# A change to a kernel

A Trainium2 kernel in raw Bass. Each change is traced through the code before it is run; then its result is given, and at the end why.

## The inputs

From the reference program:

~~~python
D_MODEL = 1024
BATCH = 1
SEQ = 128
DEPTH = 2
DEC_BATCH = 1
DEC_SEQ = 256
PAST_LEN = 128
GRID_W = 64
N_EVEN = (DEPTH + 1) // 2
N_ODD = DEPTH // 2
CHUNK = 128
Q_BLOCK = 128
RET_HEADS = 4
RET_DK = 128
RET_DV = 128
ML_HEADS = 4
ML_DK = 128
ML_DV = 128
GQA_HEADS = 8
GQA_KV_HEADS = 2
GQA_HD = 64
DIFF_HEADS = 4
DIFF_DH = 64
ROPE_THETA = 10000.0
PEER_HEADS = 8
N_KEYS = 128
N_EXPERTS = N_KEYS * N_KEYS
PK_DIM = 256
PK_TOPK = 16
PEER_BLOCK = 128
N_MOD = 6
ALPHA = (2 * DEPTH) ** 0.25
BETA = (8 * DEPTH) ** -0.25
LN_EPS = 1e-5
RMS_EPS = 1e-6
EVEN_WIDTHS = (RET_HEADS * RET_DK, RET_HEADS * RET_DK, RET_HEADS * RET_DV, RET_HEADS * RET_DV,
               ML_HEADS * ML_DK, ML_HEADS * ML_DK, ML_HEADS * ML_DV, ML_HEADS * ML_DV, 4 * ML_HEADS)
EVEN_IN = sum(EVEN_WIDTHS)
EVEN_MIX = RET_HEADS * RET_DV + ML_HEADS * ML_DV
ODD_IN = sum(ODD_WIDTHS)
ODD_MIX = GQA_HEADS * GQA_HD + DIFF_HEADS * 2 * DIFF_DH
~~~

The reference program's inputs, by name, type and shape:

~~~text
x_prompt: float32 [1, 128, 1024]
x_sample: float32 [1, 256, 1024]
state_ret: float32 [1, 1, 2, 4, 128, 128]
state_mlstm_C: float32 [1, 1, 2, 4, 128, 128]
state_mlstm_n: float32 [1, 1, 2, 4, 128]
state_mlstm_m: float32 [1, 1, 2, 4]
cache_gqa_k: float32 [1, 1, 128, 2, 64]
cache_gqa_v: float32 [1, 1, 128, 2, 64]
cache_diff_k: float32 [1, 1, 128, 4, 2, 64]
cache_diff_v: float32 [1, 1, 128, 4, 128]
c: float32 [1, 1024]
c_ctx: float32 [1024]
ada_w: float32 [2, 1024, 6144]
ada_b: float32 [2, 6144]
ln_g: float32 [2, 2, 1024]
ln_b: float32 [2, 2, 1024]
even_w_in: float32 [1, 1024, 4112]
even_b_gate: float32 [1, 16]
ret_decay_logit: float32 [1, 2, 4]
ret_gn_g: float32 [1, 512]
ml_gn_g: float32 [1, 512]
even_w_out: float32 [1, 1024, 1024]
odd_w_in: float32 [1, 1024, 2304]
q_norm_g: float32 [1, 64]
k_norm_g: float32 [1, 64]
diff_lambda: float32 [1, 4, 64]
diff_subln_g: float32 [1, 128]
odd_w_out: float32 [1, 1024, 1024]
peer_w_q: float32 [2, 1024, 2048]
peer_sub_keys: float32 [2, 2, 128, 128]
peer_u: float32 [2, 16384, 1024]
peer_v: float32 [2, 16384, 1024]
~~~

## The kernel

This version passes the check below. Parts that the changes do not touch are left out, as marked.

~~~python
from contextlib import ExitStack
import math
import numpy as np
import concourse.bass as bass
from concourse import mybir
from concourse.alu_op_type import AluOpType as ALU
F32 = mybir.dt.float32
F32R = mybir.dt.float32r
BF16 = mybir.dt.bfloat16
F16 = mybir.dt.float16
U32 = mybir.dt.uint32
ACT = mybir.ActivationFunctionType
AX = mybir.AxisListType.X
P = 128
D = 1024
KB = D // P
TT = 3
# ... lines 18 to 26 left out
N_KEYS = 128
CH = 512
EVEN_CH = 256
JC = 4
# ... lines 31 to 58 left out
def build(nc, I, O):
# ... lines 60 to 62 left out
    def renew_semaphores(*keep):
        nc.clear_and_free_semaphores([x for x in taken_sems if all(x is not k for k in keep)])
# ... lines 65 to 77 left out
    with top:
# ... lines 79 to 122 left out
        def even_project(first_ada, HT, HH, HL, W, w_in, QKT, RV, RG, MVA, MO, LI, FF, RT, rows, KR, MHR, MLR):
# ... lines 124 to 128 left out
            with ExitStack() as st:
# ... lines 130 to 184 left out
                xt_done, xt_taken, mod_made, ht_made, h_split = (
                    sem(st, n) for n in ("x_turned", "x_taken", "first_mod_made", "ht_made", "h_split"))
# ... lines 187 to 546 left out
                def _(dve):
                    def low_part(n):
                        dve.wait_ge(w_hi, n + 1)
                        dve.tensor_tensor(WL[:, n % PARTS], W[:, n % SLOTS], WH[:, n % PARTS].bitcast(F32), ALU.subtract).then_inc(w_lo, 1)
# ... lines 551 to 616 left out
                    def mix_low(t):
                        dve.wait_ge(mix_ready, t + 1)
                        dve.wait_ge(mix_hi, t + 1)
                        dve.tensor_tensor(MLR[:, t, :, :], PG[:, :].rearrange("p (k l) -> p k l", k=H),
                                          MHR[:, :, t * P:(t + 1) * P].bitcast(F32), ALU.subtract).then_inc(mix_taken, 1)
                    def take_columns():
# ... lines 623 to 627 left out
                        for j, (t, d) in enumerate(KINDS[2:]):
                            m = MC[:, d * H:(d + 1) * H, t, :]
                            dve.tensor_tensor(WOLD[:, j, :], m[:, :, 1], m[:, :, 0], ALU.subtract).then_inc(win_sub, 1)
                        for n, (t, d) in enumerate(KINDS):
                            dve.tensor_tensor(WIN[:, n, :], COL[:, 0, t, 32 * d:32 * d + H], MC[:, d * H:(d + 1) * H, t, 0],
                                              ALU.subtract).then_inc(win_sub, 1)
# ... lines 634 to 655 left out
                    for g in range(PAIRS):
# ... lines 657 to 661 left out
                        for kb in (2 * g, 2 * g + 1):
                            dve.wait_ge(ht_made, kb + 1)
                            v.seq(dve.tensor_copy(HH[:, kb, :], HT[:, kb, :]))
                            dve.tensor_tensor(HL[:, kb, :], HT[:, kb, :], HH[:, kb, :].bitcast(F32), ALU.subtract).then_inc(h_split, 1)
# ... lines 666 to 716 left out
        def fold_norm(dve, v, l, first, n):
            sc, sh = (MOD[:, l, (first + i) * KB:(first + i + 1) * KB, :] for i in (1, 0))
            g, b = (LNC[:, i, n, :].unsqueeze(2).broadcast_to([P, KB, 2]) for i in range(2))
            v.mark(dve.tensor_tensor(FOLD[:, 0, :, :], sc, g, ALU.mult))
            v.seq(dve.tensor_tensor(FOLD[:, 1, :, :], sc, b, ALU.mult))
            v.seq(dve.tensor_tensor(FOLD[:, 1, :, :], FOLD[:, 1, :, :], sh, ALU.add))
        def norm_apply(act, t, S, root_in, root_out, scaled, normed):
            act.wait_ge(root_in, t + 1)
            act.activation(S[2][:, t, 2:3], S[2][:, t, 2:3], ACT.Sqrt).then_inc(root_out, 1)
            act.wait_ge(scaled, t + 1)
            for half in range(2):
                x = X[:, t, half * CH:(half + 1) * CH]
                act.activation(x, x, ACT.Identity, scale=S[2][:, t, 2:3], bias=S[2][:, t, 3:4]).then_inc(normed, 1)
        def turn_tile(pe, PO, t, normed, turned):
            for half in range(2):
                pe.wait_ge(normed, 2 * t + half + 1)
                for kb in range(4):
                    at = (4 * half + kb) * P
                    mm = pe.transpose(PO[:, t, half, kb * P:(kb + 1) * P], X[:, t, at:at + P], ident)
                mm.then_inc(turned, 1)
        def fold_tile(act, PO, HT, t, turned, taken, halves=1):
            c = COND[t]
            for half in range(halves):
                act.wait_ge(turned, 2 * t + half + 1)
                for kb in range(4):
                    ins = act.activation(HT[:, t, 4 * half + kb, :], PO[:, t, half, kb * P:(kb + 1) * P], ACT.Identity,
                                         scale=FOLD[:, 0, 4 * half + kb, c:c + 1], bias=FOLD[:, 1, 4 * half + kb, c:c + 1])
            ins.then_inc(taken, 1)
        def split_tile(dve, v, PO, HT, HH, HL, t, turned, taken):
            at, c = slice(t * P, (t + 1) * P), COND[t]
            dve.wait_ge(turned, 2 * t + 2)
            for kb in range(4, KB):
                v.mark(dve.tensor_scalar(HT[:, t, kb, :], PO[:, t, 1, (kb - 4) * P:(kb - 3) * P], FOLD[:, 0, kb, c:c + 1],
# ... lines 750 to 753 left out
            v.seq(dve.tensor_tensor(HL[:, :, at], HT[:, t, :, :], HH[:, :, at].bitcast(F32), ALU.subtract))
        def high_tile(act, HT, HH, t, taken, h_hi):
            act.wait_ge(taken, t + 1)
            act.activation(HH[:, :, t * P:(t + 1) * P], HT[:, t, :, :], ACT.Copy).then_inc(h_hi, 1)
        def low_tile(dve, HT, HH, HL, t, h_hi, h_lo):
            at = slice(t * P, (t + 1) * P)
            dve.wait_ge(h_hi, t + 1)
            dve.tensor_tensor(HL[:, :, at], HT[:, t, :, :], HH[:, :, at].bitcast(F32), ALU.subtract).then_inc(h_lo, 1)
# ... lines 762 to 771 left out
        def fold_high_tile(dve, v, PO, HT, HH, t, turned, taken, h_hi):
            at, c = slice(t * P, (t + 1) * P), COND[t]
            dve.wait_ge(turned, 2 * t + 2)
            for kb in range(4, KB):
                v.mark(dve.tensor_scalar(HT[:, t, kb, :], PO[:, t, 1, (kb - 4) * P:(kb - 3) * P], FOLD[:, 0, kb, c:c + 1],
# ... lines 777 to 779 left out
            dve.tensor_copy(HH[:, :, at], HT[:, t, :, :]).then_inc(h_hi, 1)
        def norm_half(dve, v, f, t, half, S, stay=False):
            at = slice(half * CH, (half + 1) * CH)
            x = X[:, t, at]
            to = f if stay else x
            v.seq(dve.tensor_tensor(f, f, GATE[:, COND[t], at], ALU.mult))
            v.seq(dve.scalar_tensor_tensor(to, x, ALPHA, f, ALU.mult, ALU.add))
            v.seq(dve.bn_stats(S[1][:, half, :], to))
        def norm_root(dve, v, t, S, root_in):
            v.seq(dve.bn_aggr(S[2][:, t, 0:2], S[1][:, :, :].rearrange("p a b -> p (a b)")))
            dve.tensor_scalar_add(S[2][:, t, 2:3], S[2][:, t, 1:2], LN_EPS).then_inc(root_in, 1)
        def norm_scale(dve, v, t, S, root_out, scaled):
            dve.wait_ge(root_out, t + 1)
            v.seq(dve.reciprocal(S[2][:, t, 2:3], S[2][:, t, 2:3]))
            dve.tensor_scalar(S[2][:, t, 3:4], S[2][:, t, 0:1], S[2][:, t, 2:3], -1.0, ALU.mult, ALU.mult).then_inc(scaled, 1)
            dve.wait_ge(scaled, t + 1)
# ... lines 796 to 804 left out
        def out_project_even(MIX, MH, MHR, MLR, WHA, WHB, W, w_at, l, HH, HL, ahead, behind, follow):
            WQ, wq_in, WQH, U, u_in, UH, PH_, PQ = follow
            with ExitStack() as st:
                first_w, h_hi, h_hi_last, h_lo, f_half = (
                    sem(st, n) for n in ("first_w_ready", "h_hi_ready", "h_hi_last_ready", "h_lo_ready", "f_half_done"))
                S = norm_tiles(st)
                at = -(-nc.sbuf_base // 32) * 32
                HT = sb(st, "next_ht", [P, TT, KB, P])
# ... lines 813 to 822 left out
                normed, x_turned, x_taken, scaled = (sem(st, n) for n in ("normed", "x_turned", "x_taken", "scaled"))
                (row_in, v_step, root_in, root_out, hr_in, hr_out, mix_ready, turned, mix_hi, taken, w_hi, w_lo, ret_first, ret_done, f_done) = (
                    sem(st, n) for n in ("rows_in", "v_step", "root_in", "root_out", "hr_in", "hr_out", "mix_ready", "turned", "mix_hi_ready",
                                         "taken", "w_hi_ready", "w_lo_ready", "ret_first_done", "ret_done", "f_done"))
# ... lines 827 to 838 left out
                def _(pe):
# ... lines 840 to 872 left out
                    for t in range(TT):
                        pe.wait_ge(taken, t + 1)
                        for n in range(2):
                            for k in range(H, KB):
                                mm = products(t, n, k)
                                if t == TT - 1 and n == 0 and k == H + 1:
                                    turn_tile(pe, PF, 0, normed, x_turned)
                            if n == 0:
                                mm.then_inc(f_half, 1)
                        mm.then_inc(f_done, 1)
                        if t == 0:
                            turn_mix(2)
                    for t in range(1, TT):
                        turn_tile(pe, PF, t, normed, x_turned)
                    pe.wait_ge(first_w, 4)
                    pe.wait_ge(h_hi, 2)
# ... lines 889 to 892 left out
                def _(act):
# ... lines 894 to 925 left out
                    norm_apply(act, 0, S, root_in, root_out, scaled, normed)
                    fold_tile(act, PF, HT, 0, x_turned, x_taken, 2)
                    norm_apply(act, 1, S, root_in, root_out, scaled, normed)
                    high_tile(act, HT, HH, 0, x_taken, h_hi)
                    fold_tile(act, PF, HT, 1, x_turned, x_taken, 2)
                    norm_apply(act, 2, S, root_in, root_out, scaled, normed)
                    high_tile(act, HT, HH, 1, x_taken, h_hi)
                    fold_tile(act, PF, HT, 2, x_turned, x_taken)
                    act.wait_ge(h_hi, 2)
                    act.wait_ge(first_w, 4)
                @block.vector
                def _(dve):
                    v = Steps(dve, v_step)
                    def w_low(p):
# ... lines 940 to 942 left out
                        dve.tensor_tensor(WL[:, n, k:k + 2, :], W[:, n, k:k + 2, :], high(n, k, 2).bitcast(F32), ALU.subtract).then_inc(w_lo, 1)
                    def head_norm(t):
# ... lines 945 to 954 left out
                        for h in range(H):
                            m = MIX[:, t, h, :]
                            v.mark(dve.tensor_scalar(m, m, HM[:, a + h, 0:1], HR[:, a + h:a + h + 1], ALU.subtract, ALU.mult))
# ... lines 958 to 961 left out
                    def mix_low(t):
                        dve.wait_ge(mix_hi, t + 1)
                        dve.tensor_tensor(ML[:, t, 0:H, :], PT[:, t % 2, :].rearrange("p (k l) -> p k l", k=H),
                                          MH[:, :, t * P:(t + 1) * P].bitcast(F32), ALU.subtract).then_inc(taken, 1)
# ... lines 966 to 978 left out
                    fold_norm(dve, v, l, 3, 2 * l)
                    mix_low(2)
                    for t in range(TT):
                        for half in range(2):
                            dve.wait_ge((f_half, f_done)[half], t + 1)
                            norm_half(dve, v, PF[:, t, half, :], t, half, S)
                        norm_root(dve, v, t, S, root_in)
                        norm_scale(dve, v, t, S, root_out, scaled)
                    low_tile(dve, HT, HH, HL, 0, h_hi, h_lo)
                    fold_high_tile(dve, v, PF, HT, HH, TT - 1, x_turned, x_taken, h_hi_last)
                    low_tile(dve, HT, HH, HL, 1, h_hi, h_lo)
                    at = slice((TT - 1) * P, TT * P)
                    dve.wait_ge(h_hi_last, 1)
                    dve.tensor_tensor(HL[:, :, at], HT[:, TT - 1, :, :], HH[:, :, at].bitcast(F32), ALU.subtract).then_inc(h_lo, 1)
                    dve.wait_ge(h_lo, TT)
        def out_project_split(MIX, MH, W, w_at, w_in, l, HH, HL, ahead, behind, follow):
            WQ, wq_in, WQH, U, u_in, UH, PH_, PQ = follow
            with ExitStack() as st:
                first_w, h_hi, h_hi_last, h_lo, f_half = (
                    sem(st, n) for n in ("first_w_ready", "h_hi_ready", "h_hi_last_ready", "h_lo_ready", "f_half_done"))
                S = norm_tiles(st)
                at = -(-nc.sbuf_base // 32) * 32
                HT = sb(st, "next_ht", [P, TT, KB, P])
# ... lines 1002 to 1008 left out
                normed, x_turned, x_taken, scaled = (sem(st, n) for n in ("normed", "x_turned", "x_taken", "scaled"))
                (v_step, root_in, root_out, turned, mix_hi, taken, w_hi, w_lo, f_done) = (
                    sem(st, n) for n in ("v_step", "root_in", "root_out", "turned", "mix_hi_ready", "taken", "w_hi_ready", "w_lo_ready",
                                         "f_done"))
# ... lines 1013 to 1025 left out
                def _(pe):
# ... lines 1027 to 1057 left out
                    for t in range(TT):
                        for half in range(2):
# ... lines 1060 to 1065 left out
                            if half == 1:
                                mm.then_inc(f_half, 1)
                            if t + 1 < TT:
                                turn_mix(2 * t + 2 + half)
                    for t in range(TT):
                        for k in range(KB):
                            mm = products(t, 1, k)
                            if t == TT - 1 and k == 3:
                                turn_tile(pe, PF, 0, normed, x_turned)
                        mm.then_inc(f_done, 1)
                    for t in range(1, TT):
                        turn_tile(pe, PF, t, normed, x_turned)
                    pe.wait_ge(first_w, 4)
                    pe.wait_ge(h_hi, 2)
# ... lines 1080 to 1083 left out
                def _(act):
                    def w_high(p):
# ... lines 1086 to 1088 left out
                        if p == 6:
                            act.wait_ge(f_half, TT)
# ... lines 1091 to 1116 left out
                    norm_apply(act, 0, S, root_in, root_out, scaled, normed)
                    fold_tile(act, PF, HT, 0, x_turned, x_taken, 2)
                    norm_apply(act, 1, S, root_in, root_out, scaled, normed)
                    high_tile(act, HT, HH, 0, x_taken, h_hi)
                    fold_tile(act, PF, HT, 1, x_turned, x_taken, 2)
                    norm_apply(act, 2, S, root_in, root_out, scaled, normed)
                    high_tile(act, HT, HH, 1, x_taken, h_hi)
                    fold_tile(act, PF, HT, 2, x_turned, x_taken)
                    act.wait_ge(h_hi, 2)
                    act.wait_ge(first_w, 4)
                @block.vector
                def _(dve):
                    v = Steps(dve, v_step)
                    def w_low(p):
                        n, k = divmod(2 * p, KB)
                        dve.wait_ge(w_hi, p + 1)
                        dve.tensor_tensor(low(n, k, 2), W[:, n, k:k + 2, :], high(n, k, 2).bitcast(F32), ALU.subtract).then_inc(w_lo, 1)
                    def mix_low(n):
                        t, half = divmod(n, 2)
                        dve.wait_ge(mix_hi, n + 1)
                        dve.tensor_tensor(ML[:, t, 4 * half:4 * half + 4, :], PT[:, n % 2, :].rearrange("p (k l) -> p k l", k=4),
                                          MH[:, 4 * half:4 * half + 4, t * P:(t + 1) * P].bitcast(F32), ALU.subtract).then_inc(taken, 1)
# ... lines 1139 to 1152 left out
                    fold_norm(dve, v, l, 3, 2 * l)
                    for t in range(TT):
                        for half in range(2):
                            dve.wait_ge((f_half, f_done)[half], t + 1)
                            norm_half(dve, v, PF[:, t, half, :], t, half, S)
                        norm_root(dve, v, t, S, root_in)
                        norm_scale(dve, v, t, S, root_out, scaled)
                    low_tile(dve, HT, HH, HL, 0, h_hi, h_lo)
                    fold_high_tile(dve, v, PF, HT, HH, TT - 1, x_turned, x_taken, h_hi_last)
                    low_tile(dve, HT, HH, HL, 1, h_hi, h_lo)
                    at = slice((TT - 1) * P, TT * P)
                    dve.wait_ge(h_hi_last, 1)
                    dve.tensor_tensor(HL[:, :, at], HT[:, TT - 1, :, :], HH[:, :, at].bitcast(F32), ALU.subtract).then_inc(h_lo, 1)
# ... lines 1166 to 1189 left out
        def peer_front(l, M, shared, rows, ada):
            (HH, HL, U, UH, UL, HG, V0, W0, PH_, HD, u_in, uh, ul, h_done, g_done, w0_in, WQ, KEY, wq_in, key_in, hg_out, WQH, PQ) = shared
            PICK0, IDIG, IDXV, IDXG, ACT0 = rows
            with ExitStack() as st:
# ... lines 1194 to 1196 left out
                for name, shape, dt in (("mod_rows", [P, 2, 256], F32), ("mod_pick", [P, 32], F32), ("q_t", [P, 2, T], F32), ("scores", [P, 2, TT, N_KEYS], F32), ("scores_rest", [P, TT, N_KEYS], F32),
# ... lines 1198 to 1202 left out
                    if name.startswith("mod") and ada is None:
# ... lines 1204 to 1212 left out
                (QT, S, SR, V, IX, IB, CA, CB, TV, TP, EQ, GS, SUM, IO) = (take[n] for n in (
# ... lines 1214 to 1238 left out
                if ada is not None:
# ... lines 1240 to 1258 left out
                def _(sp):
# ... lines 1260 to 1262 left out
                    def u_load(c):
                        sp.wait_ge(ul, JC * (c - 1))
# ... lines 1265 to 1271 left out
                    if ada is not None:
# ... lines 1273 to 1277 left out
                    for n in range(EARLY):
# ... lines 1279 to 1284 left out
                        if ada is not None and n < SEL_N:
# ... lines 1286 to 1294 left out
                    sp.dma_start(W0, WD[:, :, EARLY:EARLY + JC, :].rearrange("p g j t -> p g (j t)")).then_inc(w0_in, 16)
                    spill(EARLY // 4 - 1)
                @block.gpsimd
                def _(pool):
                    restore_x(pool, LN, ln_in, x_step, x_back)
                    if ada is not None:
# ... lines 1301 to 1304 left out
                def _(pe):
# ... lines 1306 to 1379 left out
                    for b in range(SEL_N):
                        query(b)
                        if ada is not None:
# ... lines 1383 to 1390 left out
                        if ada is not None:
                            for g in range(parts_by(b - 2) if b >= 2 else 0, parts_by(b - 1) if b else 0):
                                mod_turn(g)
                        if b or ada is None:
                            hidden(b)
                    scores(SEL_N - 1)
                    if ada is not None:
# ... lines 1398 to 1400 left out
                    for t, few in enumerate(TAIL_N):
# ... lines 1402 to 1404 left out
                        if t < TT:
                            if t == 0:
                                pe.wait_ge(s_taken, SEL_N)
                            if t == 0 and ada is not None:
# ... lines 1409 to 1422 left out
                def _(act):
# ... lines 1424 to 1433 left out
                    def score_rows(b):
# ... lines 1435 to 1437 left out
                        act.activation(S[:, b % 2, :, :], PS[:, 0:T].rearrange("p (t k) -> p t k", t=TT), ACT.Copy).then_inc(s_taken, 1)
                    def high_part(n):
                        if n % JC == 0:
                            act.wait_ge(u_in[n // JC % 2], 16 * (n // (2 * JC) + 1))
                        act.activation(UH[:, n % 2, :], U[n // JC % 2][:, n % JC, :], ACT.Copy).then_inc(uh, 1)
# ... lines 1443 to 1473 left out
                    for b in range(SEL_N):
# ... lines 1475 to 1480 left out
                        if ada is not None:
# ... lines 1482 to 1508 left out
                def _(dve):
                    v = Steps(dve, v_step)
                    def query_low(b):
                        dve.wait_ge(qh, b + 1)
                        dve.tensor_tensor(WQL[:, b % 2], WQ[:, b // 2 % 2, :, b % 2 * P:b % 2 * P + P], WQH[:, b % 2].bitcast(F32),
                                          ALU.subtract).then_inc(ql, 1)
                    def low_part(n):
                        dve.wait_ge(uh, n + 1)
                        dve.tensor_tensor(UL[:, n % 2, :], U[n // JC % 2][:, n % JC, :], UH[:, n % 2, :].bitcast(F32),
                                          ALU.subtract).then_inc(ul, 1)
# ... lines 1519 to 1533 left out
                    def select_keys(b):
                        dve.wait_ge(s_taken, b + 1)
                        top16([(S[:, b % 2, t, :], SR[:, t, :], V[:, t, b, :], IX[:, t, b, :]) for t in range(TT)])
# ... lines 1537 to 1554 left out
                    def digit_pairs():
                        v.mark(dve.scalar_tensor_tensor(DF[:, 0, :], DI[:, 2, :], -12.0, DI[:, 0, :], ALU.add, ALU.subtract))
                        v.mark(dve.tensor_tensor(DF[:, 1, :], DI[:, 3, :], DI[:, 1, :], ALU.subtract))
# ... lines 1558 to 1578 left out
                    def softmax_in():
                        v.seq(dve.tensor_copy(SUM[:, :], TV[:, :, :, 0].rearrange("p t h -> p (t h)")))
                        tv = TV[:, :, :, :].rearrange("p t h k -> p (t h) k")
                        dve.tensor_tensor(tv, tv, SUM[:, :].unsqueeze(2).broadcast_to([P, TT * PH, TOPK]), ALU.subtract).then_inc(e_in, 1)
# ... lines 1583 to 1590 left out
                    def split_gate(t):
# ... lines 1592 to 1594 left out
                        v.seq(dve.tensor_tensor(GR[:, :, :], GD[:, at, :], G1[:, at, :], ALU.subtract))
# ... lines 1596 to 1626 left out
                    if ada is not None:
# ... lines 1628 to 1654 left out
                    if ada is not None:
# ... lines 1656 to 1695 left out
        def peer_experts(l, M, shared, rows, out, behind, follow):
            (HH, HL, U, UH, UL, HG, V0, W0, PH_, HD, u_in, uh, ul, h_done, g_done, w0_in, WQ, KEY, wq_in, key_in, hg_out, WQH, PQ) = shared
            PICK0, IDIG, IDXV, IDXG, ACT0 = rows
            with ExitStack() as st:
                V1 = M.at("v_slot1", M.phase + 4096, [P, JC, D])
                W1 = M.at("w_ring1", M.phase + 20480, [P, TD // TG, JC * TG])
                VH, VL = (M.at(n, M.phase + o, [P, 3, D], F32R) for n, o in (("v_hi", 24576), ("v_lo", 36864)))
                AH, AL = (M.at(n, M.phase + o, [P, 3, TD], F32R) for n, o in (("act_hi", 49152), ("act_lo", 52224)))
                HV = M.at("hidden_in", M.phase + 55296, [P, 2, JC, TD])
                WE = M.at("early_gates", M.phase + 4096, [P, 2, TD // TG, JC * TG])
                SDW = M.at("act_columns", M.phase + 67584, [P, 4, 4, 63])
                S = (None, M.at("ln_stats", M.phase + 71616, [P, 2, 6]), M.at("ln_moments", M.phase + 71680, [P, TT, 4]))
# ... lines 1708 to 1712 left out
                LATE = N_KEYS - JC
                VHX, VLX = (M.at(n, o, [P, JC, D], F32R) for n, o in (("v_hi_late", M.u), ("v_lo_late", M.u + 16384)))
                AHX, ALX = (M.at(n, o, [P, JC, TD], F32R) for n, o in (("act_hi_late", 0), ("act_lo_late", M.u + 32768)))
                HT = M.at("next_ht", M.phase, [P, TT, KB, P])
                if out is None:
                    NHH, NHL, OW, ow_in, OWH, OWL, Z = follow
                    ow_hi, ow_lo, h_hi, h_ready, first_done, first_taken = (sem(st, n) for n in (
                        "odd_w_hi_ready", "odd_w_lo_ready", "next_h_hi", "next_h_ready", "first_odd_done", "first_odd_taken"))
                V, W = (V0, V1), (W0, W1)
                PO = ps(st, "out_ps", [P, TT, 2, CH])
                v_in, w_in = tuple(sem(st, f"v_in{n}") for n in range(2)), (w0_in, sem(st, "w_in1"))
                hg_in = [sem(st, f"hidden_in{n}") for n in range(2)]
                slot_in = [sem(st, f"row_in{n}") for n in range(RING)]
                pick_in = [sem(st, f"picked_in{n}") for n in range(4)]
                early_in, early_w, early_out = ([sem(st, f"early_{n}{b}") for b in range(2)] for n in ("hidden_in", "gates_in", "out"))
                zeroed, acts_made, rows_summed, gated, early_gated = (sem(st, n) for n in (
                    "columns_zeroed", "acts_made", "rows_summed", "hidden_gated", "early_gated"))
                x_ready, x_step, x_last, f_half = sem(st, "x_ready"), sem(st, "x_step"), sem(st, "x_last"), sem(st, "f_half_done")
                (row_in, v_step, vh, vl, a_done, o_done, root_in, root_out, x_out, f_done, scaled, normed, x_turned, x_taken) = (
                    sem(st, n) for n in ("row_in", "v_step", "vh_ready", "vl_ready", "a_done", "o_done", "root_in", "root_out",
                                         "x_out", "f_done", "scaled", "normed", "x_turned", "x_taken"))
                block = st.enter_context(nc.Block())
# ... lines 1735 to 1741 stand in the diff
                    return TG * g + i
                @block.sync
                def _(sp):
                    def load_v(m):
                        if m >= 2:
                            sp.wait_ge(vl, JC * (m - 1))
                        sp.dma_start(V[m % 2].rearrange("p j n -> p (j n)"), I["peer_v"][l, m].rearrange("p j d -> p (j d)")).then_inc(v_in[m % 2], 16)
                    def load_w(m):
                        if m >= 2:
                            sp.wait_ge(gated, m - 1)
                        j = JC * (FIRST_U + m)
                        sp.dma_start(W[m % 2], WD[:, :, j:j + JC, :].rearrange("p g j t -> p g (j t)")).then_inc(w_in[m % 2], 16)
                    def load_u(c):
                        sp.wait_ge(ul, JC * (c - 1))
                        sp.dma_start(U[c % 2].rearrange("p j n -> p (j n)"), I["peer_u"][l, c].rearrange("p j k i -> p (j k i)")).then_inc(u_in[c % 2], 16)
# ... lines 1757 to 1759 left out
                    def load_hidden(c):
# ... lines 1761 to 1764 left out
                        if c >= 2:
                            sp.wait_ge(a_done, JC * (c - 1))
# ... lines 1767 to 1781 left out
                    for m in range(2, CHUNKS):
                        load_v(m)
                        load_hidden(m)
                        if m == CHUNKS // 2 and out is not None:
                            sp.dma_start(LN[:, 0, :], spread(I["ln_g"][l, 1:2, :], D)).then_inc(row_in, 16)
                            sp.dma_start(LN[:, 1, :], spread(I["ln_b"][l, 1:2, :], D)).then_inc(row_in, 16)
                    if out is None:
                        sp.wait_ge(vl, LATE)
                        sp.wait_ge(rows_summed, QUADS)
                        load_ahead(sp, behind)
                        sp.wait_ge(ow_lo, 2)
# ... lines 1793 to 1803 left out
                def _(pe):
                    def outs(o, t, columns=(0, 1)):
                        ah, al, vh_, vl_ = (x[:, o % 3] for x in (AH, AL, VH, VL)) if o < LATE else (x[:, o - LATE] for x in (AHX, ALX, VHX, VLX))
                        at = slice((t - 1) * P, t * P)
                        for c in columns:
                            for part, (a, x) in enumerate(((ah, vh_), (ah, vl_), (al, vh_))):
                                mm = pe.matmul(PO[:, t, c, :], a[:, at], x[:, c * CH:(c + 1) * CH],
                                               start=(o == 0 and part == 0), stop=(o == N_KEYS - 1 and part == 2), skip_group_check=True)
                        return mm
                    def row_sums(i):
                        pe.wait_ge(acts_made, i + 1)
                        for j in range(4 * i, 4 * i + 4):
                            pe.wait_ge(slot_in[j % RING], 16 * (j // RING + 1))
                        for c in range(2):
                            for g in range(4):
                                mm = pe.matmul(PO[TG * g:TG * g + TG, 0, c, :], SDW[:, i % 4, g, 31 - i:63 - i],
                                               ROWS[(4 * i + g) % RING][:, c * CH:(c + 1) * CH],
                                               start=(i == 0), stop=(i == QUADS - 1), skip_group_check=True)
                        mm.then_inc(rows_summed, 1)
                    for n in range(EARLY + 1, N_KEYS):
                        hidden_products(pe, PH_, UH, UL, HH, HL, n, uh, ul, g_done, h_done)
                    for o in range(LATE):
                        pe.wait_ge(a_done, o + 1)
                        pe.wait_ge(vl, o + 1)
                        for t in range(1, TT):
                            mm = outs(o, t)
# ... lines 1830 to 1835 stand in the diff
                        outs(o, 1, (0,)).then_inc(f_half, 1)
                        outs(o, 1, (1,)).then_inc(f_done, 1)
# ... lines 1838 to 1858 stand in the diff
                        if n % JC == 0:
                            act.wait_ge(u_in[n // JC % 2], 16 * (n // (2 * JC) + 1))
                        act.activation(UH[:, n % 2, :], U[n // JC % 2][:, n % JC, :], ACT.Copy).then_inc(uh, 1)
                    def gelu(n):
                        act.wait_ge(h_done, n + 1)
                        m, j = divmod(n, 4)
                        if j == 0:
                            act.wait_ge(hg_out[m % 2], 16 * (m // 2))
                        act.activation(HG[:, m % 2, j, :], PH_[:, n % 2, 0:T], ACT.Gelu_apprx_tanh).then_inc(g_done, 1)
                    def v_part(o):
                        if o % JC == 0:
                            act.wait_ge(v_in[o // JC % 2], 16 * (o // (2 * JC) + 1))
                        if 3 <= o < LATE:
                            act.wait_ge(o_done, o - 2)
                        hi = VH[:, o % 3, :] if o < LATE else VHX[:, o - LATE, :]
                        act.activation(hi, V[o // JC % 2][:, o % JC, :], ACT.Copy).then_inc(vh, 1)
                    def odd_high(n):
                        act.wait_ge(ow_in[n], 16)
                        for a in range(0, KB, 4):
                            act.activation(OWH[n][:, a:a + 4], OW[n][:, a:a + 4], ACT.Copy).then_inc(ow_hi, 1)
                    for n in range(EARLY, N_KEYS):
                        gelu(n)
                        if n + 2 < N_KEYS:
                            high_part(n + 2)
                        if n in (N_KEYS - 12, N_KEYS - 11):
# ... lines 1884 to 1909 stand in the diff
                @block.gpsimd
                def _(pool):
                    table = I["peer_v"].rearrange("l c i j d -> (l c i j) d")
                    hidden = HD.rearrange("p m j t -> (p m j t)").unsqueeze(1)
                    def row(j):
                        t = token(j // 4, j % 4)
                        if j >= RING:
                            pool.wait_ge(rows_summed, (j - RING) // 4 + 1)
                        pool.indirect_dma_start(ROWS[j % RING], None, table,
                                                bass.IndirectOffsetOnAxis(ap=IDXV[:, t:t + 1], axis=0)).then_inc(slot_in[j % RING], 16)
                    def picks(i):
                        if i >= 4:
                            pool.wait_ge(acts_made, i - 3)
                        for g in range(4):
                            t = token(i, g)
                            pool.indirect_dma_start(ACT0[:, t:t + 1], None, hidden,
                                                    bass.IndirectOffsetOnAxis(ap=IDXG[:, t:t + 1], axis=0)).then_inc(pick_in[i % 4], 16)
                    def early_load(e):
# ... lines 1928 to 1930 left out
                        pool.dma_start(WE[:, e % 2], WD[:, :, JC * e:JC * e + JC, :].rearrange("p g j t -> p g (j t)")).then_inc(early_w[e % 2], 16)
# ... lines 1932 to 1953 left out
                    for i in range(QUADS):
# ... lines 1955 to 1957 left out
                        if i + 3 < QUADS:
                            picks(i + 3)
                    if out is not None:
                        pool.wait_ge(row_in, 32)
                        for t in range(TT - 1):
                            x = X[:, t, :]
                            pool.wait_ge(normed, 2 * t + 2)
# ... lines 1965 to 1968 left out
                    else:
                        for i, a in enumerate(range(0, KB, 4)):
                            pool.wait_ge(ow_hi, i + 1)
                            pool.tensor_tensor(OWL[0][:, a:a + 4], OW[0][:, a:a + 4], OWH[0][:, a:a + 4].bitcast(F32),
                                               ALU.subtract).then_inc(ow_lo, 1)
                        pool.wait_ge(ow_lo, 2)
                @block.vector
                def _(dve):
# ... lines 1977 to 1979 left out
                    def low_part(n):
                        dve.wait_ge(uh, n + 1)
                        dve.tensor_tensor(UL[:, n % 2, :], U[n // JC % 2][:, n % JC, :], UH[:, n % 2, :].bitcast(F32),
                                          ALU.subtract).then_inc(ul, 1)
                    def gate_chunk(m):
                        dve.wait_ge(g_done, EARLY + JC * m + JC)
# ... lines 1986 to 1993 left out
                    def v_part(o):
                        dve.wait_ge(vh, o + 1)
                        hi, lo = (VH[:, o % 3, :], VL[:, o % 3, :]) if o < LATE else (VHX[:, o - LATE, :], VLX[:, o - LATE, :])
                        dve.tensor_tensor(lo, V[o // JC % 2][:, o % JC, :], hi.bitcast(F32), ALU.subtract).then_inc(vl, 1)
                    def split_act(o):
                        c, j = divmod(o, JC)
                        if j == 0:
                            dve.wait_ge(hg_in[c % 2], 16 * (c // 2 + 1))
                        if 3 <= o < LATE:
                            dve.wait_ge(o_done, o - 2)
                        hi, lo = (AH[:, o % 3, :], AL[:, o % 3, :]) if o < LATE else (AHX[:, o - LATE, :], ALX[:, o - LATE, :])
                        v.seq(dve.tensor_copy(hi, HV[:, c % 2, j, :]))
                        dve.tensor_tensor(lo, HV[:, c % 2, j, :], hi.bitcast(F32), ALU.subtract).then_inc(a_done, 1)
                    def act_columns(i):
                        dve.wait_ge(pick_in[i % 4], 64 * (i // 4 + 1))
                        if i >= 4:
                            dve.wait_ge(rows_summed, i - 3)
# ... lines 2011 to 2014 left out
                    for n in range(EARLY, N_KEYS):
                        if n + 2 < N_KEYS:
                            low_part(n + 2)
                        if n % JC == JC - 1:
                            gate_chunk((n - EARLY) // JC)
                        if n in EARLY_AFTER:
                            gate_early(EARLY_AFTER[n])
                        if n == N_KEYS - 11:
                            v_part(0)
                        if n == N_KEYS - 10:
                            v_part(1)
                        if n == N_KEYS - 3:
                            split_act(0)
                            split_act(1)
                    v_part(2)
                    for o in range(2, N_KEYS):
# ... lines 2031 to 2050 stand in the diff
                        at = slice(P, 2 * P)
                        dve.wait_ge(x_taken, 2)
                        v.seq(dve.tensor_copy(NHH[:, :, at], HT[:, 1, :, :]))
                        dve.wait_ge(h_ready, 1)
                        dve.tensor_tensor(NHL[:, :, at], HT[:, 1, :, :], NHH[:, :, at].bitcast(F32), ALU.subtract).then_inc(h_ready, 1)
                        dve.wait_ge(h_ready, 2)
                        split_tile(dve, v, PO, HT, NHH, NHL, 2, x_turned, x_taken)
                    else:
                        x, t = X[:, TT - 1, :], TT - 1
                        dve.wait_ge(row_in, 32)
                        for half in range(2):
                            c = slice(half * CH, (half + 1) * CH)
                            f = PO[:, t, half, :]
                            v.seq(dve.scalar_tensor_tensor(f, f, S[2][:, t, 0:1], LN[:, 0, c], ALU.subtract, ALU.mult))
                            dve.scalar_tensor_tensor(x[:, c], f, S[2][:, t, 2:3], LN[:, 1, c], ALU.mult, ALU.add).then_inc(x_last, 1)
                        dve.wait_ge(x_last, 2)
        def peer_buffers(l):
            M = Map(ROOM, nc.sbuf_usable_end - ROOM)
# ... lines 2069 to 2072 left out
            HH = M.at("h_hi", 12288, [P, KB, T], F32R)
            HL = M.at("h_lo", 24576, [P, KB, T], F32R)
            U = tuple(M.at(f"u_slot{n}", M.u + 16384 * n, [P, JC, KB * P]) for n in range(2))
# ... lines 2076 to 2089 left out
        def peer(l, buffers, out=None, behind=(), follow=None):
            with ExitStack() as st:
# ... lines 2092 to 2094 left out
                V0 = M.at("v_slot0", M.v0, [P, JC, D])
                W0 = M.at("w_ring0", M.phase, [P, TD // TG, JC * TG])
# ... lines 2097 to 2108 left out
        def odd_project(HH, HL, W, w_in, WH, WL, Z, GS, LN, COLS, ctx):
            with ExitStack() as st:
# ... lines 2111 to 2126 left out
                g_in, done, taken, v_step, root_in, root_out, rows_ready, out_st = (
                    sem(st, n) for n in ("gain_in", "proj_done", "proj_taken", "v_step", "root_in", "root_out", "rows_ready", "rows_out"))
# ... lines 2129 to 2183 left out
                def _(act):
# ... lines 2185 to 2190 left out
                    for n in range(NCH):
# ... lines 2192 to 2203 left out
                        if n == QK_CH:
                            act.wait_ge(root_in, 1)
                            act.activation(MS[:, :, :], MS[:, :, :], ACT.Sqrt).then_inc(root_out, 1)
                @block.vector
                def _(dve):
                    def low_part(n):
                        for a in range(0, KB, 4):
                            if n >= READY:
                                dve.wait_ge(w_hi, 2 * (n - READY) + a // 4 + 1)
                            dve.tensor_tensor(WL[n % PARTS][:, a:a + 4], W[n % SLOTS][:, a:a + 4], WH[n % PARTS][:, a:a + 4].bitcast(F32),
                                              ALU.subtract).then_inc(w_lo, 1)
                    def mean_squares():
# ... lines 2216 to 2220 left out
                        dve.tensor_scalar(MS[:, :, :], MS[:, :, :], 1.0 / HD, RMS_EPS, ALU.mult, ALU.add).then_inc(root_in, 1)
                    def norms():
                        dve.wait_ge(root_out, 1)
# ... lines 2224 to 2231 left out
                    def rotate():
                        dve.wait_ge(taken, TT * ROPE_CH - TAKEN)
                        for t in range(TT):
                            if t:
# ... lines 2236 to 2243 left out
                                v.mark(dve.tensor_tensor(x[:, :, :, 0, :], r[0], r[1], ALU.subtract))
# ... lines 2245 to 2263 left out
        def attend(Z, GS, MIX, ctx, ahead):
            with ExitStack() as st:
# ... lines 2266 to 2280 left out
                PO = ps(st, "o_ps", [P, 2, CH])
                (squared, root_set, v_step, turned, turn_taken, l_sum, l_exp, s_done, m_ready, e_done, t_done, t_taken, o_done, o_taken,
                 root_in, root_out, scaled) = (
                    sem(st, n) for n in ("squared", "root_set", "v_step", "turned", "turn_taken", "l_sum", "l_exp", "s_done",
                                         "m_ready", "e_done", "t_done", "t_taken", "o_done", "o_taken", "root_in", "root_out", "scaled"))
# ... lines 2286 to 2300 left out
                def _(pe):
# ... lines 2302 to 2320 left out
                    def weighted(n):
# ... lines 2322 to 2326 left out
                        for c in range(2):
                            w = HD if u < 4 else P
                            for i in range(m):
# ... lines 2330 to 2332 left out
                                mm = pe.matmul(PO[:, n % 2, c * P:c * P + w], ET[:, n % 2, c, i * P:(i + 1) * P], src,
# ... lines 2334 to 2351 left out
                def _(act):
# ... lines 2353 to 2374 left out
                    def roots(t):
                        act.wait_ge(root_in, t + 1)
                        act.activation(MS[:, t, :], MS[:, t, :], ACT.Sqrt).then_inc(root_out, 1)
# ... lines 2378 to 2397 left out
                def _(dve):
# ... lines 2399 to 2414 left out
                    def heads(n):
# ... lines 2416 to 2422 left out
                        if u < 4:
                            v.mark(dve.tensor_scalar(MIX[:, t, u, 0:HD], PO[:, b, 0:HD], su[:, 0:1], None, ALU.mult))
                            dve.tensor_scalar(MIX[:, t, u, HD:P], PO[:, b, P:P + HD], su[:, 1:2], None, ALU.mult).then_inc(o_taken, 1)
                        else:
                            v.seq(dve.tensor_scalar(TMP[:, b, :], PO[:, b, P:2 * P], su[:, 1:2], None, ALU.mult))
                            dve.scalar_tensor_tensor(MIX[:, t, u, :], PO[:, b, 0:P], su[:, 0:1], TMP[:, b, :],
                                                     ALU.mult, ALU.add).then_inc(o_taken, 1)
                    def head_roots(t):
                        dve.wait_ge(squared, H * (t + 1))
                        dve.tensor_scalar(MS[:, t, :], MS[:, t, :], 1.0 / P, RMS_EPS, ALU.mult, ALU.add).then_inc(root_in, 1)
                    def head_gains(t):
                        dve.wait_ge(root_out, t + 1)
                        v.seq(dve.reciprocal(MS[:, t, :], MS[:, t, :]))
                        for h in range(H):
                            m = MIX[:, t, 4 + h, :]
                            ins = dve.scalar_tensor_tensor(m, m, MS[:, t, h:h + 1], SG[:, :], ALU.mult, ALU.mult)
                            ins.then_inc(scaled, 1)
                    maxes(0)
                    for n in range(1, len(UNITS)):
                        maxes(n)
                        if n == 1:
                            dve.wait_ge(l_exp, 1)
                            v.seq(dve.tensor_tensor(NL[:, 2:3], NL[:, 1:2], NL[:, 0:1], ALU.subtract))
# ... lines 2446 to 2457 left out
                    dve.wait_ge(scaled, TT * H)
        def mlstm(QKT, MVA, MO, MIX, rows, ahead, W, w_in, WH):
            NM, MM, COL, MC, WIN, WOLD = (rows[n] for n in ("m_rows", "run_max", "cols", "m_cols", "w_in", "w_old"))
            with ExitStack() as st:
# ... lines 2462 to 2604 left out
                def _(dve):
                    v = Steps(dve, v_step)
                    def differences(u):
# ... lines 2608 to 2610 left out
                        if t:
                            dve.tensor_tensor(QS[:, t - 1, d, :, :], mb, MC[:, d * H:(d + 1) * H, t, 1:2].broadcast_to([P, H, P]),
                                              ALU.subtract).then_inc(q_sub, 1)
                        e = EE[:, t, d, :, :]
                        dve.tensor_tensor(e, mb, COL[:, 0, t, 32 * d:32 * d + H].unsqueeze(2).broadcast_to([P, H, P]),
                                          ALU.subtract).then_inc(mb_taken, 1)
# ... lines 2617 to 2672 left out
        with ExitStack() as ev:
            ht_at = -(-nc.sbuf_base // 32) * 32
            HT = sb(ev, "HT", [P, KB, T])
# ... lines 2676 to 2705 left out
            with ExitStack() as pr:
                SLOTS = 2
                HH = sb(pr, "h_hi", [P, KB, T], F32R)
# ... lines 2709 to 2722 left out
        OW = [nc.alloc_sbuf_tensor_at(unique("odd_w_slot"), [P, KB, 384], F32, offset=ROOM + o)[:, :, :] for o in (77824, 93696)]
        ow_in = [sem(top, f"odd_w_in{n}") for n in range(2)]
        next_h = tuple(nc.alloc_sbuf_tensor_at(unique(n), [P, KB, T], F32R, offset=ROOM + o)[:, :, :] for n, o in (("h_hi", 12288), ("h_lo", 24576)))
        ODD_SPLIT = 122624
        OWH, OWL = ([nc.alloc_sbuf_tensor_at(unique(n), [P, KB, 384], F32R, offset=ROOM + ODD_SPLIT + o + 24576 * i)[:, :, :] for i in range(2)]
                    for n, o in (("odd_w_hi", 0), ("odd_w_lo", 12288)))
        Z = nc.alloc_sbuf_tensor_at(unique("odd_rows"), [P, TT, 2304], F32, offset=ROOM + 36864)[:, :, :]
# ... lines 2730 to 2785 left out
def layout(**a):
# ... lines 2787 to 2792 left out
    d = {
# ... lines 2794 to 2818 left out
        "peer_u": np.ascontiguousarray(a["peer_u"].reshape(DEPTH, N_KEYS, N_KEYS // JC, JC, KB, P)
                                       .transpose(0, 2, 5, 3, 4, 1)),
        "peer_v": np.ascontiguousarray(a["peer_v"].reshape(DEPTH, N_KEYS, N_KEYS // JC, JC, D)
# ... lines 2822 to 2847 left out
~~~

## The check

Each version is built for the chip and then run in the instruction-level simulator with its race detector on. The run must end, and the outputs must be finite and agree with the reference within bounds. A version can fail by a data race, a semaphore race, a deadlock, NaN or inf, wrong values, a read of memory that it has not written, or a refusal by the build. The simulator fills memory that was never written with NaN and refuses most reads of bytes that still belong to an earlier tile.

## Change 1, to the kernel above

~~~diff
--- before.py
+++ after.py
@@ -1735,7 +1735,7 @@
                 CHUNKS, FIRST_U = N_KEYS // JC, EARLY // JC
                 GATED = CHUNKS - FIRST_U
                 QUADS = P // 4
-                QUAD_AFTER = [15 + i * (LATE - 17) // (QUADS - 1) for i in range(QUADS)]
+                QUAD_AFTER = [13 + i * 103 // (QUADS - 1) for i in range(QUADS)]
                 EARLY_AFTER = {EARLY + 2 + 7 * e // 2: e for e in range(FIRST_U)}
                 assert QUAD_AFTER[-1] < LATE and max(EARLY_AFTER) < N_KEYS - 6
                 def token(i, g):
@@ -1830,6 +1830,8 @@
                         mm.then_inc(o_done, 1)
                         if o in QUAD_AFTER:
                             row_sums(QUAD_AFTER.index(o))
+                        if o == LATE - 2 and out is None:
+                            turn_tile(pe, PO, 0, normed, x_turned)
                     for o in range(LATE, N_KEYS):
                         pe.wait_ge(a_done, o + 1)
                         pe.wait_ge(vl, o + 1)
@@ -1838,21 +1840,20 @@
                     for c in range(2):
                         for o in range(LATE, N_KEYS):
                             mm = outs(o, 2, (c,))
-                            if c == 0 and o == LATE and out is None:
-                                turn_tile(pe, PO, 0, normed, x_turned)
                         mm.then_inc((f_half, f_done)[c], 1)
                     if out is None:
-                        turn_tile(pe, PO, 1, normed, x_turned)
                         for t in range(2):
                             pe.wait_ge(h_ready, t + 1)
-                            pe.wait_ge(ow_lo, 2)
                             for k in range(KB):
+                                if t == 0 and k % 4 == 0:
+                                    pe.wait_ge(ow_lo, k // 4 + 1)
                                 for part, (w, h) in enumerate(((OWH[0], NHH), (OWH[0], NHL), (OWL[0], NHH))):
                                     mm = pe.matmul(PH_[:, t, 0:OW[0].shape[-1]], h[:, k, t * P:(t + 1) * P], w[:, k, :],
                                                    start=(k == 0 and part == 0), stop=(k == KB - 1 and part == 2))
                             mm.then_inc(first_done, 1)
                             if t == 0:
-                                turn_tile(pe, PO, 2, normed, x_turned)
+                                for tile in (1, 2):
+                                    turn_tile(pe, PO, tile, normed, x_turned)
                 @block.scalar
                 def _(act):
                     def high_part(n):
@@ -1884,26 +1885,26 @@
                             v_part(n - N_KEYS + 12)
                     for o in range(2, N_KEYS):
                         v_part(o)
+                        if o == LATE - 1:
+                            norm_apply(act, 0, S, root_in, root_out, scaled, normed)
                     if out is None:
+                        fold_tile(act, PO, HT, 0, x_turned, x_taken, 2)
+                        act.wait_ge(x_taken, 1)
+                        act.activation(NHH[:, :, 0:P], HT[:, 0, :, :], ACT.Copy).then_inc(h_hi, 1)
                         act.wait_ge(a_done, N_KEYS)
                         act.wait_ge(o_done, LATE)
                         odd_high(0)
-                        norm_apply(act, 0, S, root_in, root_out, scaled, normed)
-                        fold_tile(act, PO, HT, 0, x_turned, x_taken, 2)
                         norm_apply(act, 1, S, root_in, root_out, scaled, normed)
-                        act.wait_ge(x_taken, 1)
-                        act.activation(NHH[:, :, 0:P], HT[:, 0, :, :], ACT.Copy).then_inc(h_hi, 1)
+                        norm_apply(act, 2, S, root_in, root_out, scaled, normed)
                         fold_tile(act, PO, HT, 1, x_turned, x_taken, 2)
-                        norm_apply(act, 2, S, root_in, root_out, scaled, normed)
+                        fold_tile(act, PO, HT, 2, x_turned, x_taken)
                         odd_high(1)
-                        fold_tile(act, PO, HT, 2, x_turned, x_taken)
                         act.wait_ge(ow_hi, 4)
                         for t in range(2):
                             act.wait_ge(first_done, t + 1)
                             act.activation(Z[:, t, 0:OW[0].shape[-1]], PH_[:, t, 0:OW[0].shape[-1]], ACT.Copy).then_inc(first_taken, 1)
                         act.wait_ge(first_taken, 2)
                     else:
-                        norm_apply(act, 0, S, root_in, root_out, scaled, normed)
                         norm_apply(act, 1, S, root_in, root_out, scaled, normed)
                         act.wait_ge(root_in, TT)
                         act.activation(S[2][:, 2, 2:3], S[2][:, 2, 2:3], ACT.Sqrt).then_inc(root_out, 1)
@@ -2031,20 +2032,23 @@
                         split_act(o)
                         if o + 1 < N_KEYS:
                             v_part(o + 1)
+                        if o == LATE - 4 and out is None:
+                            fold_norm(dve, v, l + 1, 0, 2 * l + 1)
+                        if o in (LATE - 3, LATE - 2):
+                            dve.wait_ge(rows_summed, QUADS)
+                            norm_half(dve, v, PO[:, 0, o - LATE + 3, :], 0, o - LATE + 3, S)
+                        if o == LATE - 2:
+                            norm_root(dve, v, 0, S, root_in)
+                            norm_scale(dve, v, 0, S, root_out, scaled)
                         if o + 1 in QUAD_AFTER:
                             act_columns(QUAD_AFTER.index(o + 1))
                     if out is None:
-                        fold_norm(dve, v, l + 1, 0, 2 * l + 1)
-                    for t in range(TT):
+                        dve.wait_ge(h_hi, 1)
+                        dve.tensor_tensor(NHL[:, :, 0:P], HT[:, 0, :, :], NHH[:, :, 0:P].bitcast(F32), ALU.subtract).then_inc(h_ready, 1)
+                    for t in range(1, TT):
                         for half in range(2):
-                            if t == 0:
-                                dve.wait_ge(rows_summed, QUADS)
-                            else:
-                                dve.wait_ge((f_half, f_done)[half], JC + t - 1)
+                            dve.wait_ge((f_half, f_done)[half], JC + t - 1)
                             norm_half(dve, v, PO[:, t, half, :], t, half, S, stay=(t == TT - 1 and out is not None))
-                            if t == TT - 1 and half == 0 and out is None:
-                                dve.wait_ge(h_hi, 1)
-                                dve.tensor_tensor(NHL[:, :, 0:P], HT[:, 0, :, :], NHH[:, :, 0:P].bitcast(F32), ALU.subtract).then_inc(h_ready, 1)
                         norm_root(dve, v, t, S, root_in)
                         norm_scale(dve, v, t, S, root_out, scaled)
                     if out is None:
~~~

### Trace

1. The hunks, in order.
 - H1: `QUAD_AFTER` becomes `13 + i * 103 // (QUADS - 1)`. It places `row_sums` on PE and `act_columns` on DVE.
 - H2: PE calls `turn_tile(pe, PO, 0, ...)` after `o == LATE - 2` when `out is None`. This touches the PO tile 0 banks, `normed` and `x_turned`.
 - H3: the old turn of tile 0 goes. The turns of tiles 1 and 2 both move behind the first odd product, and `ow_lo` is waited per half of k.
 - H4: on ACT, `norm_apply(0)` moves after `v_part(LATE - 1)` for both values of `out`. Fold 0 and the NHH copy come before the `a_done` and `o_done` waits, and fold 2 comes before `odd_high(1)`.
 - H5: on DVE, `fold_norm` runs at o=LATE-4, the norm of tile 0 at LATE-3 and LATE-2, and the NHL write of tile 0 right after the loop. The later norm loop covers t=1,2.

2. Numbers of H1. N_KEYS=128 and JC=4 give LATE=124 and QUADS=32. The values are 13, 16 (103//31=3), 19 (206//31=6), ..., i=15: 13+49=62, ..., i=31: 116. They rise by 3 or 4, so `index` is unique, and 116 < 124 meets the assert. DVE makes columns i at o+1, so set 0 at o=12 and set 31 at o=115, both inside `range(2, N_KEYS)`. `act_columns(i)` waits `rows_summed >= i-3`, which PE gives after the o of set i-4, well behind. PE waits `acts_made` for a set that DVE issues after `split_act(o-1)` and `v_part(o)`, none of which needs that row sum. No cycle appears in the printed lines. The omitted Pool lines of the quad loop cannot be judged.

3. Does the early norm of tile 0 lock PE, ACT and DVE?
 - DVE at o=121 runs `split_act(121)` (needs `o_done` 119) and `v_part(122)`, then waits `rows_summed` 32, met after PE's o=116. It runs `norm_half` on half 0.
 - At o=122, `split_act(122)` needs `o_done` 120. `v_part(123)` needs `vh` 124, for which ACT needs `o_done` 121, i.e. PE through o=120. PE has `a_done` 121 and `vl` 121 for that.
 - DVE then gives `root_in` 1 and waits `root_out` 1. ACT reaches `norm_apply(0)` straight after `v_part(123)`, and chunk 30 was loaded on `vl >= 116`.
 - ACT waits `scaled` 1 and gives `normed` 2. PE at o=122 has `a_done` 123 and `vl` 123, finishes, and waits `normed` 1 and 2. ACT needs nothing of PE beyond `o_done` 121.
 No cycle.

4. PSUM. PO is [P,3,2,512] fp32, six banks, with tile 0 on the first two. DVE rewrites `PO[:, 0, half, :]` while PE writes t=1,2, which are other banks. The row sums stop at i=31, before `rows_summed` 32. The transposes overwrite tile 0 only after `normed`, which follows `root_in`, which follows DVE's sequenced reads. Can a transpose disturb the open groups of tiles 1 and 2? The Trainium skill's PSUM page limits the cleared written-bits to the bank of the output, so those partial sums are kept.

5. Fold 0 now precedes `a_done` 128. HT is at M.phase, 4096 bytes per tile, so tile 0 is phase..4096. W0 holds 8*128*4=4096 bytes at the same place. V1, still to be read for o=124..127, starts at phase+4096. W0's last use is `gate_chunk` at n=127 at the latest, before the DVE expert loop, and `scaled` orders that before fold 0. V1 and WE are untouched by tile 0. HT tiles 1 and 2 do lie on V1, but folds 1 and 2 stay behind `act.wait_ge(a_done, N_KEYS)`. DVE issues `v_part(127)` at o=126, before `split_act(127)`, and ACT's own `v_part(127)` is earlier. Closed.

6. The NHH copy is also before those waits. NHH is ROOM+12288..24576, the bytes of HH. HH's last readers are the hidden products of n=127, and ACT waited `h_done` 128 in `gelu(127)`. Could a live expert buffer lie there? VH (written from n=116), AH (n=125), the U slots and V0 are all live together with HH, so a passing kernel cannot have them on it. VHX and VLX sit at the U slots. AHX is 0..4096. ALX is M.u+32768..36864; since 32768 bytes of U cannot fit below 12288, M.u is at least 36864. ROWS is dead after `rows_summed` 32, which precedes fold 0 anyway. Closed.

7. Moments and FOLD. S sits at phase+71616 and phase+71680, past SDW (67584+4032=71616) and past HV (ends 63488). Writing S at o=121 touches no printed live buffer. `fold_norm` at o=120 reads MOD and LNC and writes FOLD, whose first reader is fold 0, behind `scaled`. How GATE and MOD were filled is in omitted lines; this block's printed code has no wait for them in the earlier order either, and none was removed.

8. `ow_lo` by halves. Pool writes `OWL[0][:, a:a + 4]` for a=0,4 with one increment each, after `ow_hi` i+1. PE waits 1 at k=0 and 2 at k=4, and k=0..3 read only the first half of OWH and OWL. Might Pool's second increment arrive first? The GPSIMD page says an instruction completes only when all eight cores have finished it, and each core takes them in turn, so completion keeps order. t=1 runs on the same PE after the wait for 2. Closed.

9. The tail for `out is None`.
 - After `v_part(127)` ACT folds 0 (`x_turned` 2 from o=122), copies NHH and gives `h_hi` 1. DVE writes NHL and gives `h_ready` 1.
 - ACT runs `odd_high(0)`. SP loads after `vl` 124 and `rows_summed` 32, with no need of later ACT work. Pool then gives `ow_lo` 1 and 2.
 - DVE norms 1 and 2 wait `f_half`/`f_done` 4 and then 5. PE gives four for tile 1 and one for tile 2 before it waits `h_ready`. ACT answers with norms 1 and 2, so `normed` is 6.
 - PE finishes product 0, then turns 1 and 2, so `x_turned` is 6. ACT's fold 1 makes `x_taken` 2, DVE writes NHH/NHL tile 1 and gives `h_ready` 2, and PE takes t=1.
 All waits are met. PH_ bank t is read by ACT only after `first_done`.

10. Fold 2 now precedes `odd_high(1)`. Could HT tile 2 lie on OW1 (being loaded) or on OWH1? ACT writes only its lower half, 2048 bytes between tile 1 and the upper half. DVE's `split_tile` wrote the upper half, and tile 1 was live, without any order against `odd_high(1)` before. A 12288-byte block over the lower half alone would have to cover one of those. So a new overlap is ruled out.

11. Branch `out` given. `norm_apply(0)` occurs once, at o=123, and the duplicate in the tail is removed. DVE's tile 0 norm is unconditional too, so `root_in` is 1, 2, 3 in order. Pool's `normed >= 2` for t=0 is just met sooner, and `row_in` 32 still guards LN. Each of `normed`, `root_out` and `scaled` keeps one incrementing engine.

12. Weighing: no fault was found. The riskiest new access is ACT's write of HT tile 0 and NHH while experts 124..127 are still in use. It is closed by W0's exact 4096 bytes, V1 starting at M.phase+4096, and `act.wait_ge(h_done, n + 1)`. The remaining doubt is in the omitted placements and Pool lines. The forecast is a pass.

Verdict before the run: it passes the check (chance of passing: 87 in 100).

### Result

The version passed the check. It also gave the right result on a Trainium2 chip.

## Why change 1 passed

A near version deadlocked:

~~~text
DeadlockException: Deadlock detected!
simulate(): machine quiescent with 47 timeline(s) still parked — deadlock:
  core 0 I-12262: parked on SemWait { wait: SyncWait { sync_type: semaphore, id: 227, ant_name: Some("normed_2"), wait_mode: sem_ge_imm, wait_value: Some(1), wait_reg: None }, receive_overhead_ns: 29 }
  core 0 I-12913: parked on SemWait { wait: SyncWait { sync_type: semaphore, id: 222, ant_name: Some("root_in_2"), wait_mode: sem_ge_imm, wait_value: Some(1), wait_reg: None }, receive_overhead_ns: 8 }
[cut]
~~~

From that version to this one:

~~~diff
--- before.py
+++ after.py
@@ -2038,7 +2038,6 @@
                             dve.wait_ge(rows_summed, QUADS)
                             norm_half(dve, v, PO[:, 0, o - LATE + 3, :], 0, o - LATE + 3, S)
-                        if o == LATE - 1:
+                        if o == LATE - 2:
                             norm_root(dve, v, 0, S, root_in)
-                        if o == LATE:
                             norm_scale(dve, v, 0, S, root_out, scaled)
                         if o + 1 in QUAD_AFTER:
~~~

The place most easily broken is the handshake for tile 0 inside the expert loop. ACT runs `norm_apply(act, 0, ...)` right after `v_part(123)`, so its `v_part(124)` sits behind `root_in >= 1`. DVE must give that increment before it needs the split of expert 124.

Here `if o == LATE - 2:` puts `norm_root` and `norm_scale` at o=122. DVE's preceding `v_part(123)` waits only `vh >= 124`, which ACT gave before it stopped. ACT then gets `root_in` and `scaled`, and PE gets `normed` 1 and 2 at its o=122.

In the near version `norm_root` stood at o=123, after DVE's `v_part(124)`. That call waits `vh >= 125`, given only by ACT's `v_part(124)`, which is queued behind `root_in >= 1`: a cycle. The message shows `root_in_2` and `normed_2` each awaited at 1, matching ACT and PE. The parked DVE wait on `vh` is likely, since the message is cut. The deciding rule comes from the code: each engine's instructions wait in queue order, so an increment may not stand behind a wait that depends on it.

Moving only `norm_root` to o=122 was not run.

The trace in hindsight. The forecast was right. Step 3 decided it: it recounted `vh` 124 and placed `root_in` 1 before any need for expert 124, the very link the near version breaks. One detail of step 1 is false: only the turn of tile 1 moves behind the first odd product, since the turn of tile 2 already stood there under `if t == 0:`. Nothing later rests on it. Step 12 ranks the writes of HT and NHH as riskiest, while the near run shows the handshake of step 3 was the closest edge. Step 5's "W0's last use is `gate_chunk` at n=127" depends on the unprinted `EARLY` for the slot's parity; the bound holds either way. Steps 6 and 10 infer placements from left-out lines, and steps 2, 7 and 12 leave Pool, setup or placement lines open. The pass settles these for the simulator, and the correct chip result agrees.

To carry over. When a cross-engine handshake is moved into a pipelined loop, check on each engine that the awaited increment comes before the first call that needs the stalled engine's next item; one iteration later can close a cycle.
